# A change to a kernel

A Trainium2 kernel in raw Bass. Each change is traced through the code before it is run; then its result is given, and at the end why.

## The inputs

From the reference program:

~~~python
D_MODEL = 1024
BATCH = 1
SEQ = 256
DEPTH = 2
MLA_HEADS = 4
QK_NOPE_DIM = 128
QK_ROPE_DIM = 64
QK_HEAD_DIM = QK_NOPE_DIM + QK_ROPE_DIM
V_HEAD_DIM = 128
Q_LORA_RANK = 256
KV_LORA_RANK = 128
ROPE_THETA = 10000.0
SB_HEADS = 4
SB_HEAD_DIM = 128
D_FF = 2816
CONV_WIDTH = 3
BLOCK_Q = 128
SUB = 16
N_SUB = BLOCK_Q // SUB
EPS = 1e-6
N_MOD = 6
MLA_WIDTH = MLA_HEADS * V_HEAD_DIM
SB_WIDTH = SB_HEADS * SB_HEAD_DIM
IN_SPLITS = (Q_LORA_RANK, KV_LORA_RANK, QK_ROPE_DIM, SB_WIDTH, SB_WIDTH, SB_WIDTH, D_MODEL, D_MODEL)
D_IN = sum(IN_SPLITS)
IN_SPLIT_POINTS = [sum(IN_SPLITS[:i + 1]) for i in range(len(IN_SPLITS) - 1)]
GRID_W = 64
CTX_LEN = 256
HEAD_DIM = 64
N_HEADS_A = 8
N_KV_A = 2
N_HEADS_B = 8
N_KV_B = 2
BRANCH_WIDTH = 512
CONV_K = 3
WINDOW = 128
Q_BLOCK = 128
N_BRANCH = 3
N_EXPERTS = 16
EXPERT_HIDDEN = 1024
CAPACITY_FACTOR = 2
ROPE_BASE = 10000.0
NEG_INF = -1e30
KV_A = N_KV_A * HEAD_DIM
KV_B = N_KV_B * HEAD_DIM
KV_END = 2 * KV_A + 2 * KV_B
def setup_inputs(seed=0):
    out = dict(first_inputs(seed))
    for name, value in second_inputs(seed + 1).items():
        if name != "x":
            out[name + "_2"] = value
    return out
def setup_inputs(seed=0):
    import zlib
    import numpy as np
    out = dict(_drawn_inputs(seed))
    spreads = {}
    factors = {'g_norm1': 7.918,
     'b_in': 6.365,
     'g_q_lat': 8.0,
     'g_kv_lat': 8.0,
     'g_q_head': 8.0,
     'g_k_head': 8.0,
     'g_norm2': 5.15,
     'b_conv': 5.183,
     'ctx_2': 2.939,
     'g_mix_2': 5.053,
     'g_ffn_2': 17.013,
     'qg_a_2': 38.721,
     'kg_a_2': 37.868,
     'qg_b_2': 50.464,
     'kg_b_2': 58.255,
     'sink_b_2': 8.0}
    for name, (base, spread) in spreads.items():
        noise = np.random.default_rng([zlib.crc32(name.encode()), seed]).standard_normal(out[name].shape)
        drawn = base * np.exp(spread * noise) if base else spread * noise
        out[name] = __import__('jax').numpy.asarray(drawn.astype(out[name].dtype))
    for name, factor in factors.items():
        out[name] = (out[name] * factor).astype(out[name].dtype)
    return out
~~~

## The kernel

This version passes the check below. Parts that the changes do not touch are left out, as marked.

~~~python
from contextlib import ExitStack
import numpy as np
import concourse.bass as bass
from concourse import mybir
F32 = mybir.dt.float32
I32 = mybir.dt.int32
U32 = mybir.dt.uint32
ALU = mybir.AluOpType
ACT = mybir.ActivationFunctionType
AX = mybir.AxisListType.X
P = 128
T = 256
D = 1024
KT = D // P
SLOTS = 6
CH = 4096
EPS = 1e-6
FF = 2816
FT = FF // P
# ... lines 20 to 31 left out
def each(name, n):
    return [(name, i) for i in range(n)]
def shares(phase, site, t=0):
    def part(name, i, js, streams):
        return [(name, 4 * i + j, s) for j in js for s in streams]
    def run(name, tiles, streams):
# ... lines 38 to 44 stand in the diff
        if site == "second":
            return part("own", 7, range(4), (0,))
        if site == "heads":
            return part("own", 8 + t, range(4), (0,))
        c = t // 2
        if site == "up" and c < 2:
            return part("own", 10 + c, half, (0,))
        if site == "up" and c < 10:
            return part("next", c // 2 - 1, (2 * (c % 2) + t % 2,), (0,) if phase == "b0" else (0, 1))
        return []
    both = (0, 1) if phase == "d0" else (0,)
    if site == "a":
        return run("own", (16 + t,), both)
    if phase == "d0":
        if site == "b":
            return run("own", (24 + t,), both)
        if site == "c":
            return run("own", (36 + t,), both)
        return (run("own", range(33, 36), both) if t == 0 else []) + run("next", range(4 * t, 4 * t + 4), both)
    if site == "b":
        return run("own", range(24 + 2 * t, 26 + 2 * t) if t < 6 else (), both)
    if site == "c":
        return run("own", range(36 + 2 * t, 38 + 2 * t) if t < 6 else (), both)
    return []
# ... lines 69 to 123 left out
    return [("htok", 2 * tok) for tok in range(2 if layer else 4)]
def last_turns(layer):
    return [("htok", 2 * tok + 1) for tok in range(2 if layer else 4)]
def plan(phase):
# ... lines 128 to 134 stand in the diff
        out += each("br", 4) + [x for t in range(4, KT) for x in (("gates", t), ("br", t))]
        out += each("out", KT) + [("ss2", 0), ("up", 0), ("upv", 0)] + each("up", FT)[1:]
        out += [("ssx", 0)] * (phase == "b1") + each("down", KT)
    elif phase in ("d0", "d1"):
        layer = int(phase[1])
        out = [("ss1", 0)] + [("ssx", 0)] * layer + dense_jobs(layer) + branch_jobs("b", phase)
# ... lines 141 to 144 left out
    else:
# ... lines 146 to 149 left out
        for e in range(1, GROUP):
            out += [("eg", e), ("eu", e)]
            out += [("cols", 0)] + each("bc", 1 if phase[1] == "1" else 2) if g == 0 and e == 1 else []
            out += [("eh", e - 1), ("ey", e - 1)]
        out += [("eh", GROUP - 1), ("ey", GROUP - 1)] + (each("xs", KT) if g < GROUPS - 1 else [])
        out += each("scat", 2 * KT if phase == "e03" else KT)
        return each("pad", -len(out) % 8) + out
# ... lines 157 to 169 stand in the diff
    if phase[0] == "d":
        nexts = each("next", 4) if phase == "d0" else []
        return [("kv", 0), ("qa", 0), ("qb", 0), ("gatea", 0), ("own", 4), ("wa", 0), ("own", 5), ("gatea", 1), ("gateb", 0),
                ("own", 6), ("wb", 0), ("own", 7), ("gateb", 1), ("own", 8), ("conv", 0), ("conv", 1)] + nexts[:1] + \
            [("conv", 2)] + nexts[1:] + [("gatec", 0), ("wc", 0), ("own", 9), ("own", 10), ("gatec", 1), ("own", 11),
# ... lines 175 to 183 left out
NUMBER = {ph: {x: j for j, x in enumerate(PLANS[ph])} for ph in PHASES}
CONST = {}
ROUND = 12582912.0
TWO_PI = (6.28125, 0.0019350051879882812, 3.019916e-07)
PER = {
# ... lines 189 to 195 stand in the diff
    "b1": {
        "raw_ready": 8, "sq_ready": 18, "norm_log": 3, "root_ready": 6, "h_ready": 24, "act_step": 11,
        "log_ready": 1, "sb_ready": 4, "probs_ready": 8, "conv_ready": 22, "gate_ready": 22, "first_gate": 1,
        "gain_ready": 1, "up_ready": 1, "sum_ready": 2, "h_scaled": 24, "dve_step": 93, "softplus_ready": 1,
# ... lines 200 to 236 left out
NC_FIRST = CONST["window"][0]
NC_BOTH = CONST["rowhalf"][0]
NC_SECOND = NC_BOTH + NC_COLS - NC_FIRST
NC_ROOM = NC_FIRST + 1536
# ... lines 241 to 251 left out
class Book:
    def __init__(self, nc, ctx, per):
        self.nc, self.ctx, self.per = nc, ctx, per
        self.signals, self.engine, self.loop, self.seen, self.totals = [], None, None, {}, {}
    def semaphore(self, name):
        s = Signal(self, name)
        self.signals.append(s)
        return s
# ... lines 260 to 277 left out
class Signal:
    def __init__(self, book, name):
        self.book, self.name = book, name
        self.sem = book.ctx.enter_context(book.nc.semaphore(name))
        self.base = self.taken = self.made = self.all = 0
    def inc(self):
        self.made += 1
        self.all += 1
        return self.sem, 1
    def take(self, n=1):
        self.taken += n
        return self.sem, self.base + self.taken
    def skip(self, n=1):
        self.taken += n
class Rings:
    def __init__(self, nc, ctx):
        self.banks = [ctx.enter_context(nc.psum_tensor(f"bank{b}", [P, 512], F32)) for b in range(8)]
        self.full_sem = [ctx.enter_context(nc.semaphore(f"bank{b}_full")) for b in range(8)]
        self.free_sem = [ctx.enter_context(nc.semaphore(f"bank{b}_free")) for b in range(8)]
        self.slot_full = [ctx.enter_context(nc.semaphore(f"slot{s}_full")) for s in range(SLOTS)]
        self.slot_used = [ctx.enter_context(nc.semaphore(f"slot{s}_used")) for s in range(SLOTS)]
    def phase(self, name):
        self.name = name
        self.job0 = self.chunk0 = 0
        for ph in PHASES[:PHASES.index(name)]:
            self.job0 += len(PLANS[ph]) // 8
            self.chunk0 += CHUNKS[ph]
# ... lines 305 to 307 left out
    def bank(self, job, i=0):
        return self.banks[NUMBER[self.name][job, i] % 8]
    def full(self, job, i=0):
        b, n = self.use(job, i)
        return self.full_sem[b], n
    def free(self, job, i=0):
        b, n = self.use(job, i)
        return self.free_sem[b], n
    def filled(self, job, i=0):
        return self.full_sem[NUMBER[self.name][job, i] % 8], 1
# ... lines 318 to 323 stand in the diff
    def evac(self, job, i=0):
        b, n = self.use(job, i)
        return self.free_sem[b], n + 1
def two_stacks(nc, weights, held, const, par1, par2, c_rows, x_cols, positions, out, per):
    ctx = ExitStack()
    with ctx:
        def sb(name, shape, dt=F32):
            return ctx.enter_context(nc.sbuf_tensor(name, shape, dt))
        book = Book(nc, ctx, per)
        R = Rings(nc, ctx)
        ring = sb("ring", [P, SLOTS, CH])
        cst = sb("cst", [P, NC_ROOM])
# ... lines 336 to 338 left out
        mod_next = sb("mod_next", [P, 48, 2])
        mod = sb("mod", [P, 48, 2])
        gains = sb("gains", [P, KT, 2])
        small = sb("small", [P, 48])
        one1 = sb("one1", [1, P])
        X = sb("X", [P, KT, 2 * T])
# ... lines 345 to 353 left out
        ident, ones, block64 = const_of("ident"), const_of("ones"), const_of("block64")
# ... lines 355 to 367 left out
        def q1(L, name, j=0, w=1):
            at, _ = PAR1[name]
            return pars1[:, L, at + j:at + j + w]
# ... lines 371 to 373 left out
        def area(at, *shape):
            n = int(np.prod(shape))
            assert at + n <= WORK, (at, shape)
            a = work[:, at:at + n]
            if len(shape) == 2:
                a = a.rearrange("p (a b) -> p a b", a=shape[0])
            if len(shape) == 3:
                a = a.rearrange("p (a b c) -> p a b c", a=shape[0], b=shape[1])
            return a
        qf, kf = area(0, 6, T), area(1536, 6, T)
        sq = area(3072, 11, T)
        ms, rs = area(5888, 6, T), area(7424, 6, T)
        sp = area(8960, H1, 384)
        zm = area(10496, H1, 384)
        qsb, ksb = area(12032, H1, T), area(13056, H1, T)
        vmla = area(14080, 2, 512)
        krw, lat = h[:, 0, T:2 * T], h[:, 1:4, T:2 * T]
        latsq = h[:, 4:7, T:2 * T]
        vsb = X[:, 0:4, T:2 * T]
# ... lines 393 to 395 left out
        merged1 = area(8960, KT, T)
        sig1, tmp1 = area(11008, 2, 512), area(12032, 2, 512)
        hid = area(0, FT, T)
        conv1, sg1 = area(5632, 3, 512), area(7168, 2, T)
# ... lines 400 to 406 stand in the diff
        vt2 = area(2048, 4, 256)
        qf2, qb2 = area(3072, 4, 512), area(5120, 4, 512)
        y2 = {"a": qf2, "b": qb2, "c": area(0, 4, 512)}
        y2_first = {**y2, "c": area(3072, 4, 512)}
# ... lines 411 to 465 left out
        def blocks_of(places):
# ... lines 467 to 472 left out
            assert len(out) == CH // 512
            return out
        def weight_mix(n):
            at = (11264, 12800, 11264, 5120, 11264, 5120, 11264)[n]
# ... lines 477 to 494 stand in the diff
        held_in = [ctx.enter_context(nc.semaphore(f"held{n}_in")) for n in range(len(HELD_ALL))]
        vrow = room[:, 512:1536].rearrange("p (a b) -> p a b", a=2)
        posi = area(1280, T).bitcast(I32)
        csig = area(12032, 6, 512)
        craw = area(8960, 3 * D)[0:1]
        ang = area(0, 5, T)
        block = ctx.enter_context(nc.Block())
        @block.sync
# ... lines 503 to 519 stand in the diff
                        sp_.wait_ge(R.slot_used[s], i)
                        sp_.dma_start(ring[:, s, :], weights[bass.ds(i * SLOTS + s, 1)].rearrange("a p c -> (a p) c"))\
                           .then_inc(R.slot_full[s], 16)
            def single(c, arrived):
                s = c % SLOTS
                sp_.wait_ge(R.slot_used[s], c // SLOTS)
                if arrived is None:
                    sp_.dma_start(ring[:, s, :], weights[c]).then_inc(R.slot_full[s], 16)
                    return
                for j in range(4):
                    cols = slice(j * D, (j + 1) * D)
                    sp_.dma_start(ring[:, s, cols], weights[c, :, cols]).then_inc(arrived[j] if j < 3 else R.slot_full[s], 16)
# ... lines 532 to 541 left out
            for a, b in ((0, 4), (4, 7), (7, 8)):
                sp_.wait_ge(*R.evac("scat", b - 1))
                sp_.dma_start(out[:, a:b], X[:, a:b, 0:T]).then_inc(out_done, 16)
            sp_.wait_ge(out_done, 48)
        @block.gpsimd
        def _(pool):
# ... lines 548 to 551 left out
            pool.wait_ge(*R.evac("lat", 3))
# ... lines 553 to 556 left out
            pool.dma_start(X[:, :, T:2 * T], x_cols[:, 1]).then_inc(second_in, 16)
            pool.dma_start(cst[:, NC_BOTH:NC_SECOND], const[:, NC_FIRST:NC_COLS]).then_inc(second_in, 16)
# ... lines 559 to 598 left out
        def _(pe):
            book.start("PE")
            used = []
            def mm(o, l, r, start, stop, signal=None, turn=False):
                ins = nc.tensor.matmul(o, l, r, start=start, stop=stop, is_transpose=True) if turn else \
                    nc.tensor.matmul(o, l, r, start=start, stop=stop)
                if signal is not None:
                    ins.then_inc(*signal)
                elif used:
                    ins.then_inc(R.slot_used[used.pop(0) % SLOTS], 1)
            def product(job, i, groups):
                pe.wait_ge(*R.free(job, i))
                last = len(groups) - 1
                for g, (cols, terms) in enumerate(groups):
                    for n, (l, r) in enumerate(terms):
                        end = n == len(terms) - 1
                        mm(cols, l, r, n == 0, end, R.filled(job, i) if end and g == last else None)
            def turned(job, i, pieces):
                pe.wait_ge(*R.free(job, i))
# ... lines 618 to 621 left out
            def tile_of(c, k, j, w=512):
                return ring[:, c % SLOTS, k * w + j * P:k * w + (j + 1) * P]
            def sumsq(job, nt, each=1):
                pe.wait_ge(*R.free(job))
                bank = R.bank(job)
                for k in range(KT):
                    if k % each == 0:
                        pe.wait_ge(*tile_squared.take())
# ... lines 630 to 633 left out
            def from_h(job, i, c, j, nt, streams=0):
                pe.wait_ge(*R.free(job, i))
                bank = R.bank(job, i)
                for k in range(KT):
                    if streams:
                        pe.wait_ge(*h_ready.take(streams))
                    mm(bank[:, 0:nt], tile_of(c, k, j), h[:, k, 0:nt], k == 0, k == KT - 1,
                       R.filled(job, i) if k == KT - 1 else None)
            def from_raw(job, i, c, j, ready=None):
                pe.wait_ge(*R.free(job, i))
                for k in range(KT):
                    if ready:
# ... lines 646 to 669 stand in the diff
                        pe.wait_ge(*R.evac("lat", 3))
                        product("sslat", 0, [(bank[:, 0:T], [(ones, latsq[:, 0]), (ones, latsq[:, 1])]),
                                             (bank[:, T:512], [(ones, latsq[:, 2])])])
                for i in range(H1):
                    if i == 0:
                        pe.wait_ge(*R.evac("ksb", 3))
                    product("z", i, [(R.bank("z", i)[:, 0:T], [(ksb[:, i, 0:P], qsb[:, i, :])]),
                                     (R.bank("z", i)[:, T:384], [(ksb[:, i, P:T], qsb[:, i, P:T])])])
                pe.wait_ge(*R.loaded(low))
# ... lines 679 to 689 left out
                def head_squares(job, s0, rope):
                    for m in range(2):
                        pe.wait_ge(*R.free(job, m))
# ... lines 693 to 703 left out
                pe.wait_ge(*R.loaded(vs))
# ... lines 705 to 708 left out
                pe.wait_ge(*softplus_ready.take())
                for i in range(H1):
                    bank = R.bank("cum", i)
                    pe.wait_ge(*R.free("cum", i))
# ... lines 713 to 718 left out
                def both_gates(t):
                    cm, cs = R.chunk("gm", t // 4), R.chunk("gs", t // 4)
                    if t % 4 == 0:
                        pe.wait_ge(*R.loaded(cm))
                        pe.wait_ge(*R.loaded(cs))
# ... lines 724 to 729 left out
                for i in range(H1):
                    pe.wait_ge(*sb_ready.take())
                    bank = R.bank("sb_v", i)
                    if i == 0:
                        pe.wait_ge(*R.evac("vsb", 1))
                    pe.wait_ge(*R.free("sb_v", i))
# ... lines 736 to 738 left out
                def two_scores(i0):
                    for i in range(i0, i0 + 4):
                        hd, qt = divmod(i, 2)
                        n = (qt + 1) * P
                        pe.wait_ge(*R.free("s", i))
# ... lines 744 to 771 left out
                wm, ws = R.chunk("wm"), R.chunk("ws")
# ... lines 773 to 849 left out
            def dense(layer):
# ... lines 851 to 974 left out
                for s in range(nt // T):
                    rows = slice(32 * s, 32 * s + 16)
# ... lines 977 to 1010 left out
            def gate_pair(b, t):
# ... lines 1012 to 1019 left out
                first = n == 0
# ... lines 1021 to 1058 left out
            def experts(layer, g):
# ... lines 1060 to 1150 left out
                if last and layer == 0:
# ... lines 1152 to 1154 left out
                    def squares_of(s, tiles):
                        R.phase("d1")
                        job = ("ss1", "ssx")[s]
                        for t in tiles:
                            if t == 0:
                                pe.wait_ge(*R.free(job))
                            pe.wait_ge(*tile_squared.take())
# ... lines 1162 to 1182 left out
            pe.wait_ge(*one_ready.take())
# ... lines 1184 to 1200 left out
        def _(act):
# ... lines 1202 to 1209 left out
            def settle(ins):
                ins.then_inc(*act_step.inc())
                act.wait_ge(*act_step.take())
            def squares(job, nt, signal, tiles=range(KT)):
                for t in tiles:
                    act.wait_ge(*R.evac(job, t))
                    A(h[:, t, 0:nt], X[:, t, 0:nt], ACT.Square).then_inc(*signal.inc())
            def squares_few(layer, nt, tiles):
                room = few[layer].shape[1]
                for t in tiles:
                    act.wait_ge(*R.evac("out", t))
                    if t == room or t > room + 1:
                        act.wait_ge(*square_added.take())
                    A(few[layer][:, t % room, 0:nt], X[:, t, 0:nt], ACT.Square).then_inc(*sq_ready.inc())
            def squares_raw(job, tile0, signal, ready):
                for t in range(KT):
                    act.wait_ge(*R.evac(job, t))
                    A(h[:, t, 0:T], X[:, t, 0:T], ACT.Square).then_inc(*signal.inc())
                    if t == 0:
                        act.wait_ge(*gain_ready.take())
                        A(raw[:, :, T:T + 1], mod[:, tile0:tile0 + KT, 0:1], ACT.Copy)
                    A(raw[:, t, 0:T], X[:, t, 0:T], ACT.Identity, scale=gains[:, t, 0:1]).then_inc(*ready.inc())
            def norm_root(job, r, t):
                act.wait_ge(*R.full(job))
                A(r, R.bank(job)[:, 0:r.shape[1]], ACT.Ln, bias=const_of("eps"), scale=1.0 / D).then_inc(*norm_log.inc())
                act.wait_ge(*norm_log.take())
                settle(A(r, r, ACT.Exp, scale=-0.5))
                A(t, r, ACT.Square).then_inc(*root_ready.inc())
            def root(m, r, t):
                settle(A(r, m, ACT.Ln))
                settle(A(r, r, ACT.Exp, scale=-0.5))
                A(t, r, ACT.Square).then_inc(*root_ready.inc())
            def shifts(tile0, streams):
                for k in range(KT):
                    for s in streams:
                        act.wait_ge(*h_scaled.take())
# ... lines 1246 to 1259 stand in the diff
                    A(latsq[:, j] if j < 3 else sq[:, 10], bank, ACT.Square, bias=q1(L, "b_lat", j)).then_inc(*R.freed("lat", j))
                for job, to in (("qsb", qsb), ("ksb", ksb)):
                    for j in range(4):
                        act.wait_ge(*R.full(job, j))
                        A(to[:, j], R.bank(job, j)[:, 0:T], ACT.Identity, bias=q1(L, "b_" + job, j)).then_inc(*R.freed(job, j))
                    if job == "qsb":
                        act.wait_ge(*R.evac("sslat"))
                        root(ms[:, 0:2], rs[:, 0:2], sq[:, 0:2])
                if L == 0:
                    for n in range(2):
                        act.wait_ge(*angle_ready.take())
                        A(trig[:, n], ang[:, 1 + n], ACT.Sin).then_inc(*angles_done.inc())
# ... lines 1272 to 1275 left out
                A(sp[:, :, :], sp[:, :, :], ACT.Ln, bias=1.0).then_inc(*log_ready.inc())
                for j in range(10):
# ... lines 1278 to 1281 left out
                    A(sq[:, s], bank, ACT.Square).then_inc(*R.freed(job, i))
# ... lines 1283 to 1288 left out
                def both_gates(t):
# ... lines 1290 to 1294 left out
                    A(sig1[:, t % 2, T:512], bank[:, T:512], func, bias=q1(L, "b_gs", t)).then_inc(*R.freed("gates", t))
                act.wait_ge(*sb_ready.take(H1))
                both_gates(0)
                for i in range(H1):
                    act.wait_ge(*R.full("sb_v", i))
                    A(ysb[:, i], R.bank("sb_v", i)[:, 0:T], ACT.Copy).then_inc(*R.freed("sb_v", i))
                for job, i in mla_heads():
                    if job == "gates":
                        if i == 1:
                            both_gates(i)
                        elif i == 2:
# ... lines 1306 to 1308 left out
                            A(sig1[:, :, :], sig1[:, :, :], ACT.Sigmoid).then_inc(*first_gate.inc())
                    elif job == "s":
                        n, u = (i % 2 + 1) * P, i % 4
                        act.wait_ge(*top_ready.take())
                        A(sc1[:, u, 0:n], sc1[:, u, 0:n], ACT.Exp, bias=small[:, 4 + u:5 + u],
                          accum_out=small[:, 8 + u:9 + u]).then_inc(*probs_ready.inc())
                    elif job == "turn":
                        act.wait_ge(*R.full("turn", i))
                        A(pt1[:, i % 2], R.bank("turn", i)[:, 0:384], ACT.Copy).then_inc(*R.freed("turn", i))
                    else:
                        act.wait_ge(*R.full("mla_v", i))
                        A(ymla[:, i], R.bank("mla_v", i)[:, 0:T], ACT.Copy).then_inc(*R.freed("mla_v", i))
# ... lines 1321 to 1327 left out
                for p in range(FT + 1):
                    if p < FT:
                        act.wait_ge(*(R.full("up", p) if p else up_ready.take()))
# ... lines 1331 to 1333 left out
                        for half in range(2):
                            i = half * FT + p
                            ins = A(cv[:, half * T:(half + 1) * T], up_of(p, half), ACT.Identity,
                                    scale=q1(L, "cw", 2 * 2 * FT + i), bias=q1(L, "cb", i))
# ... lines 1338 to 1527 left out
        def _(dve):
            book.start("DVE")
            TS, TT, STT = nc.vector.tensor_scalar, nc.vector.tensor_tensor, nc.vector.scalar_tensor_tensor
            def settle(ins):
                ins.then_inc(*dve_step.inc())
                dve.wait_ge(*dve_step.take())
            def wide(a, n=2):
                return a.unsqueeze(1).to_broadcast([P, n, a.shape[1]])
            def modulate(jobs, junk, front=None):
                for n, (name, t, s) in enumerate(jobs):
                    c = R.chunk(name, t // 4)
                    if n == 0 and front is not None:
                        dve.wait_ge(front, 16)
                    elif n == 0 or jobs[n - 1][1] // 4 != t // 4:
                        dve.wait_ge(*R.loaded(c))
                    row = crow[:, 0] if R.name in ("a0", "b0") or R.name == "b1" and name == "own" else crow[:, 1 + s]
                    to = mod_next if name == "next" else mod
                    tile = ring[:, c % SLOTS, (t % 4) * D:(t % 4 + 1) * D]
                    first = n + 1 < len(jobs) and jobs[n + 1][1] == t
                    ins = STT(junk[:, :] if first else tile, tile, 1.0, row, ALU.mult, ALU.mult, accum_out=to[:, t, s:s + 1])
                    if first:
                        ins.then_inc(*product_done.inc())
                    elif n and jobs[n - 1][1] == t:
                        dve.wait_ge(*product_done.take())
                    if (n == len(jobs) - 1 or jobs[n + 1][1] // 4 != t // 4) and t % 4 == 3:
                        ins.then_inc(R.slot_used[c % SLOTS], 1)
            def biased(b_ada, t0, n):
                settle(TT(mod[:, t0:t0 + n], mod[:, t0:t0 + n], b_ada[:, t0:t0 + n].unsqueeze(2).to_broadcast([P, n, 2]), ALU.add))
            def modulation(b_ada, g, signal=dve_step):
                settle(TT(mod[:, 0:16], mod_next[:, 0:16], b_ada[:, 0:16].unsqueeze(2).to_broadcast([P, 16, 2]), ALU.add))
                gain(g, 8, signal)
            def gain(g, tile0, signal=dve_step):
                settle_to(STT(gains[:, :, :], mod[:, tile0:tile0 + 8], 1.0, g.unsqueeze(2).to_broadcast([P, KT, 2]), ALU.add, ALU.mult), signal)
# ... lines 1561 to 1592 left out
            def add_square(k, nt, ready):
                if k >= 0:
                    dve.wait_ge(*sq_ready.take())
                if k >= 1:
                    dense = R.name[0] == "d"
                    own = few[int(R.name[1])] if dense else h
# ... lines 1599 to 1615 left out
            def first_stack(L):
                if L:
                    norm("ss1", ms[:, 0], rs[:, 0], sq[:, 0], (0,))
                    for j in range(2):
                        dve.wait_ge(*R.full("lat", j))
                        TT(shifted[:, j:j + 1], R.bank("lat", j)[:, T:T + 1], q1(L, "b_lat", j), ALU.add)
                        TT(lat[:, j], R.bank("lat", j)[:, 0:T], rs[:, 0], ALU.mult).then_inc(*R.freed("lat", j))
# ... lines 1623 to 1625 left out
                dve.wait_ge(*R.full("sslat"))
                mean(ms[:, 0], R.bank("sslat")[:, 0:T], 256, "sslat")
                mean(ms[:, 1], R.bank("sslat")[:, T:512], 128, "sslat").then_inc(*R.freed("sslat"))
                dve.wait_ge(*R.evac("sslat"))
# ... lines 1630 to 1633 left out
                for i in range(H1):
                    dve.wait_ge(*R.full("z", i))
                    STT(zm[:, i], R.bank("z", i)[:, 0:384], SC_SB, const_of("past"), ALU.mult, ALU.add).then_inc(*R.freed("z", i))
                dve.wait_ge(*R.evac("z", H1 - 1))
                if L == 0:
                    dve.wait_ge(*angles_done.take(2))
                    settle(TS(trig[:, 1], trig[:, 1], const_of("sign"), None, ALU.mult))
                modulate(shares(R.name, "second"), spent)
                dve.wait_ge(*log_ready.take())
                STT(sp[:, :, :], zm[:, :, :], 0.0, sp[:, :, :], ALU.max, ALU.add).then_inc(*softplus_ready.inc())
# ... lines 1644 to 1661 left out
                for i in range(2):
                    dve.wait_ge(*R.full("vsb", i))
                    TT(X[:, 2 * i:2 * i + 2, T:2 * T], R.bank("vsb", i)[:, :].rearrange("p (a b) -> p a b", a=2),
                       vrow[:, L].rearrange("p (a b) -> p a b", a=2), ALU.add).then_inc(*R.freed("vsb", i))
# ... lines 1666 to 1678 left out
                def scores(i):
# ... lines 1680 to 1682 left out
                    STT(sc1[:, u, 0:n], R.bank("s", i)[:, 0:n], SC_MLA, mask, ALU.mult, ALU.add).then_inc(*R.freed("s", i))
                    dve.wait_ge(*R.evac("s", i))
                    settle(nc.vector.tensor_reduce(small[:, u:u + 1], sc1[:, u, 0:n], AX, ALU.max))
                    TS(small[:, 4 + u:5 + u], small[:, u:u + 1], -1.0, None, ALU.mult).then_inc(*top_ready.inc())
                def normed(i):
# ... lines 1688 to 1690 left out
                    TS(sc1[:, u, 0:n], sc1[:, u, 0:n], small[:, 12 + u:13 + u], None, ALU.mult).then_inc(*probs_normed.inc())
# ... lines 1692 to 1698 left out
                for t in range(KT):
                    dve.wait_ge(*R.full("br", t))
                    if t == 0:
                        dve.wait_ge(*first_gate.take())
                    elif t >= 2:
                        dve.wait_ge(*R.evac("gates", t))
# ... lines 1705 to 1710 stand in the diff
                norm("ss2", ms[:, 0], rs[:, 0], ms[:, 2], (0,))
                firsts = [R.bank(job) for job in ("up", "upv")]
                for n, job in enumerate(("up", "upv")):
                    dve.wait_ge(*R.full(job))
                    nc.vector.tensor_copy(shifted[:, n:n + 1], firsts[n][:, T:T + 1])
# ... lines 1716 to 1748 left out
                if L:
                    dve.wait_ge(second_in, 48)
                    modulation(q2(0, "b_ada", 0, 48), q2(0, "g1", 0, 8))
                    dve.wait_ge(*sq_ready.take(2))
# ... lines 1753 to 1765 left out
            def dense(layer):
# ... lines 1767 to 1883 left out
                rows = 32 * (nt // T) - 16
# ... lines 1885 to 1949 left out
            def settle_to(ins, signal):
                ins.then_inc(*signal.inc())
                dve.wait_ge(*signal.take())
# ... lines 1953 to 1972 left out
            def mix_weights(n):
# ... lines 1974 to 1981 left out
                TT(s4, a12, s2, ALU.subtract).then_inc(*weights_mixed.inc())
            def gate_pair(n, share, nt):
# ... lines 1984 to 1986 left out
                dve.wait_ge(*base_kept.take())
# ... lines 1988 to 1999 left out
                dve.wait_ge(*gates_open.take())
# ... lines 2001 to 2057 left out
            nc.vector.memset(one1[:, :], 1.0).then_inc(*one_ready.inc())
            nc.vector.memset(mod_next[:, :, :], 0.0)
            settle(nc.vector.memset(mod[:, :, :], 0.0))
            R.phase("a0")
            def rows(js):
                for j in js:
                    dve.wait_ge(*c_ready.take())
# ... lines 2065 to 2070 stand in the diff
                modulate(jobs[2:], spent)
            rows((0, 1))
# ... lines 2073 to 2079 stand in the diff
            for L in range(2):
# ... lines 2081 to 2097 stand in the diff
                R.phase(f"d{layer}")
                dense(layer)
                for g in range(GROUPS):
                    R.phase(PASSES[layer][g])
                    experts(layer, g)
# ... lines 2103 to 2114 left out
def chunks_of(i, stack, l):
    out = {}
    def put(name, a):
        out.update({(name, n): c for n, c in enumerate(a)})
    if stack == 1:
        w = i["w_in"][l]
        put("lat", chunked(np.concatenate([w[:, 0:448], w[:, 384:448]], 1), 512))
        for name, a in (("qsb", 448), ("ksb", 960), ("vsb", 1472)):
            put(name, chunked(w[:, a:a + 512], 512))
        uq = i["w_uq"][l].reshape(256, 4, 192)
        uq = np.concatenate([uq[:, :, :128].reshape(256, 512), uq[:, :, 128:].reshape(256, 256)], 1)
        ukv = i["w_ukv"][l].reshape(128, 4, 2, 128).transpose(0, 2, 1, 3).reshape(128, 1024)
        put("low", padded(np.concatenate([chunked(uq, 768), chunked(ukv, 1024)], 2)))
        put("gm", chunked(w[:, 1984:3008], 512))
        put("gs", chunked(w[:, 3008:4032], 512))
        put("wm", chunked(i["w_branch_mla"][l], 1024))
        put("ws", chunked(i["w_branch_sb"][l], 1024))
        put("out", chunked(i["w_out"][l], 512))
        put("up", chunked(i["w_up"][l].reshape(D, 2, 11, 256).transpose(0, 2, 1, 3).reshape(D, 2 * FF), 512))
        put("down", np.concatenate([padded(chunked(i["w_down"][l][a:a + 1024, half:half + 512], 512))
                                    for half in (0, 512) for a in range(0, FF, 1024)]))
        return out
    w, wb = i["w_in_2"][l], i["w_branch_2"][l]
    put("kv", chunked(w[:, 0:512], 512))
    put("qa", chunked(w[:, 512:1024], 512))
    put("qb", chunked(w[:, 1024:1536], 512))
    put("conv", chunked(w[:, 1536:3072].reshape(D, 3, 4, 128)[:, [1, 2, 0]].transpose(0, 2, 1, 3).reshape(D, 1536), 512))
    for n, b in enumerate("abc"):
        put("gate" + b, chunked(w[:, 3072 + n * 1024:3072 + (n + 1) * 1024], 512))
        put("w" + b, chunked(wb[n], 1024))
    put("out", chunked(i["w_out_2"][l], 512))
    return out
def stream(i):
    ada = [np.asarray(a).T.reshape(12, 4, P, D).transpose(0, 2, 1, 3).reshape(12, P, CH) for a in (*i["w_ada"], *i["w_ada_2"])]
    out, kept = [ada[0][0:4]], []
    for phase, l, stack in (("b0", 0, 1), ("b1", 1, 1), ("d0", 0, 2), ("e00", 0, 0), ("d1", 1, 2), ("e10", 1, 0)):
        if stack:
            named = chunks_of(i, stack, l)
            here = 2 * (stack - 1) + l
            named.update({("own", n): c for n, c in enumerate(ada[here])})
            named.update({("next", n): c for n, c in enumerate(ada[here + 1])} if here < 3 else {})
            out.append(np.stack([named[x] for x in CHUNK_PLANS[phase]]))
# ... lines 2157 to 2165 left out
def params(i):
    f = feature_cols
    b = i["b_in"]
    lat = np.concatenate([b[:, 0:448], b[:, 384:448]], 1)
    heads = lambda g: np.concatenate([f(g[:, :128]), f(np.concatenate([g[:, 128:], g[:, 128:]], 1))], -1)
# ... lines 2171 to 2180 left out
def kernel(**inputs):
# ... lines 2182 to 2185 left out
    streamed, kept = stream(i)
# ... lines 2187 to 2200 left out
~~~

## The check

Each version is built for the chip and then run in the instruction-level simulator with its race detector on. The run must end, and the outputs must be finite and agree with the reference within bounds. A version can fail by a data race, a semaphore race, a deadlock, NaN or inf, wrong values, a read of memory that it has not written, or a refusal by the build. The simulator fills memory that was never written with NaN and refuses most reads of bytes that still belong to an earlier tile. The race detector takes semaphore waits and drains, with what follows from them, as order. Queue order serves between TensorE's matmuls and transposes, except in the row-tile case below; on another engine it does not order a compute instruction's write after an earlier compute instruction's read, whatever the distance. It also counts as data races, when nothing orders them, two engines on one PSUM bank and 32-partition quadrant, reads included; two matmuls from different row tiles of one tiling mode into one bank and quadrant; and two Pool instructions in which different Q7 cores both read or both write the same 16 partitions, the cores being counted from each operand's start partition. A wait on an engine's compute instruction covers its earlier compute instructions. Most reads of SBUF or PSUM bytes last written under another tensor's name are refused, padding included.

## Change 1, to the kernel above

~~~diff
--- before.py
+++ after.py
@@ -38,7 +38,10 @@
         return [(name, j, s) for j in tiles for s in streams]
     half = (0, 1) if t % 2 == 0 else (2, 3)
     if phase == "a0":
-        return [x for i in range(4) for x in part("next", i, range(4), (0,))]
+        return [x for i in (2, 3, 0, 1) for x in part("next", i, range(4), (0,))]
+    if phase == "b0" and site in ("first", "second", "heads", "branches"):
+        chunks = {"first": (4, 5), "second": (6,), "heads": (7 + t,), "branches": (9,) if t == 3 else ()}[site]
+        return [x for i in chunks for x in part("own", i, range(4), (0,))]
     if phase[0] == "b":
         if site == "first":
             return [x for i in range(4, 7) for x in part("own", i, range(4), (0,))]
@@ -128,7 +131,9 @@
     if phase == "a0":
         return each("row", 6) + each("pad", 2)
     if phase[0] == "b":
-        out = [("ss1", 0)] + each("lat", 4) + each("qsb", 4) + [("sslat", 0)] + each("ksb", 4) + each("z", 4)
+        out = [("ss1", 0)] + each("lat", 4)
+        out += [("shrow", 0), ("qsb", 0), ("shcol", 0)] + each("qsb", 4)[1:] if phase == "b0" else each("qsb", 4)
+        out += [("sslat", 0)] + each("ksb", 4) + each("z", 4)
         out += each("q", 6) + each("k", 4) + each("vmla", 2) + each("ssq", 2) + each("ssk", 2) + each("vsb", 2)
         out += each("cum", 4) + [("swap", 0), ("swap", 1), ("gates", 0)] + each("sb_v", 4)
         out += mla_heads()
@@ -157,13 +162,18 @@
     return out + each("pad", -len(out) % 8)
 HELD = {"e00": [("gu", 3), ("gu", 6), ("gu", 7)], "e10": [("gu", 3), ("gu", 6), ("gu", 7), ("dn", 0), ("dn", 1)]}
 HELD_ALL = [(phase, x) for phase in ("e00", "e10") for x in HELD[phase]]
+AHEAD = [("next", 2), ("next", 3), ("lat", 0), ("next", 0), ("next", 1), ("qsb", 0)]
 def plan_chunks(phase):
     if phase == "a0":
-        return each("next", 4)
-    if phase[0] == "b":
+        return AHEAD
+    if phase == "b0":
+        out = [("own", 4), ("ksb", 0), ("own", 5), ("low", 0), ("own", 6), ("vsb", 0), ("own", 7), ("own", 8),
+               ("gm", 0), ("gs", 0), ("wm", 0), ("ws", 0), ("own", 9), ("gm", 1), ("gs", 1), ("out", 0), ("out", 1)]
+    elif phase == "b1":
         out = [("lat", 0), ("own", 4), ("qsb", 0), ("own", 5), ("ksb", 0), ("own", 6), ("low", 0), ("own", 7),
                ("vsb", 0), ("own", 8), ("own", 9), ("gm", 0), ("gs", 0), ("wm", 0), ("ws", 0),
                ("gm", 1), ("gs", 1), ("out", 0), ("out", 1)]
+    if phase[0] == "b":
         for c in range(11):
             out += [("up", c)] + ([("own", 10 + c)] if c < 2 else [("next", c // 2 - 1)] if c in (2, 4, 6, 8) else [])
         return out + each("down", 6)
@@ -189,7 +199,7 @@
     "b0": {
         "raw_ready": 8, "angles_done": 2, "sq_ready": 16, "norm_log": 2, "root_ready": 5, "h_ready": 16,
         "act_step": 10, "log_ready": 1, "sb_ready": 4, "probs_ready": 8, "conv_ready": 22, "gate_ready": 22,
-        "first_gate": 1, "gain_ready": 2, "up_ready": 1, "sum_ready": 1, "h_scaled": 16, "dve_step": 108,
+        "first_gate": 1, "gain_ready": 3, "shift_known": 1, "up_ready": 1, "sum_ready": 1, "h_scaled": 16, "dve_step": 106,
         "softplus_ready": 1, "lat_ready": 1, "q_scaled": 1, "k_scaled": 1, "q_ready": 1, "k_ready": 1,
         "top_ready": 8, "probs_normed": 8, "merged_ready": 8, "hid_ready": 22, "angle_ready": 2,
     },
@@ -318,6 +328,8 @@
     def freed(self, job, i=0):
         return self.free_sem[NUMBER[self.name][job, i] % 8], 1
     def chunk(self, name, i=0):
+        if self.name == "b0" and name in ("lat", "qsb"):
+            return AHEAD.index((name, i))
         return self.chunk0 + CHUNK_PLANS[self.name].index((name, i))
     def loaded(self, c):
         return self.slot_full[c % SLOTS], 16 * (c // SLOTS + 1)
@@ -400,7 +412,8 @@
         spent = area(14080, D)
         qsum = area(13568, 512)
         raw = area(11008, KT, T + 1)
-        shifted = small[:, 40:42]
+        shifted = small[:, 40:44]
+        front_raw, shift_row = X[:, :, T:2 * T], area(13568, 512)
         room = cst[:, NC_FIRST:NC_FIRST + 1536]
         trig = room[:, 0:512].rearrange("p (a b) -> p a b", a=2)
         kf2, kg2 = area(0, 2, 512), area(1024, 2, 512)
@@ -477,18 +490,19 @@
             return [area(at + 512 * i, 4, P) for i in range(3)]
         def weight_part(c, j, m, k):
             return ring[:, c % SLOTS, :].rearrange("p (k f) -> p k f", k=8)[:, 4 * k:4 * k + 4, (j + m) * P:(j + m + 1) * P]
-        names = ("weights_mixed", "tokens_mixed", "gates_open", "base_kept", "head_squared", "square_added", "raw_ready", "next_raw", "gain_ready", "up_ready", "matrix_ready", "shift_ready", "picks_ready", "one_ready", "angles_done", "logits_copied", "sq_ready", "tile_squared", "sum_ready", "next_sum", "norm_log", "root_ready", "h_scaled", "h_ready", "act_step", "dve_step", "log_ready", "k_moved",
+        names = ("weights_mixed", "tokens_mixed", "gates_open", "base_kept", "head_squared", "square_added", "raw_ready", "next_raw", "shift_known", "gain_ready", "up_ready", "matrix_ready", "shift_ready", "picks_ready", "one_ready", "angles_done", "logits_copied", "sq_ready", "tile_squared", "sum_ready", "next_sum", "norm_log", "root_ready", "h_scaled", "h_ready", "act_step", "dve_step", "log_ready", "k_moved",
                  "softplus_ready", "lat_ready", "q_scaled", "k_scaled", "sb_ready", "q_ready", "k_ready", "top_ready",
                  "probs_ready", "probs_normed", "merged_ready", "conv_ready", "gate_ready", "hid_ready", "c_ready", "product_done",
                  "angle_ready", "rows_ready", "picked_ready", "egate_ready", "logits_ready", "affinities_ready",
                  "parts_ready", "values_ready", "first_gate", "moved_by_act", "moved_by_dve")
-        (weights_mixed, tokens_mixed, gates_open, base_kept, head_squared, square_added, raw_ready, next_raw, gain_ready, up_ready, matrix_ready, shift_ready, picks_ready, one_ready, angles_done, logits_copied, sq_ready, tile_squared, sum_ready, next_sum, norm_log, root_ready, h_scaled, h_ready, act_step, dve_step, log_ready, k_moved, softplus_ready,
+        (weights_mixed, tokens_mixed, gates_open, base_kept, head_squared, square_added, raw_ready, next_raw, shift_known, gain_ready, up_ready, matrix_ready, shift_ready, picks_ready, one_ready, angles_done, logits_copied, sq_ready, tile_squared, sum_ready, next_sum, norm_log, root_ready, h_scaled, h_ready, act_step, dve_step, log_ready, k_moved, softplus_ready,
          lat_ready, q_scaled, k_scaled, sb_ready, q_ready, k_ready, top_ready, probs_ready, probs_normed,
          merged_ready, conv_ready, gate_ready, hid_ready, c_ready, product_done, angle_ready, rows_ready, picked_ready,
          egate_ready, logits_ready, affinities_ready, parts_ready, values_ready, first_gate, moved_by_act, moved_by_dve) = [book.semaphore(n) for n in names]
         c_in, const_in, par_in, x_in, second_in, pos_in, out_done = [ctx.enter_context(nc.semaphore(n)) for n in (
             "c_in", "const_in", "par_in", "x_in", "second_in", "pos_in", "out_done")]
         front_in = [ctx.enter_context(nc.semaphore(f"front{n}_in")) for n in range(4)]
+        lat_in = ctx.enter_context(nc.semaphore("lat_in"))
         bias_in = ctx.enter_context(nc.semaphore("bias_in"))
         tables_in = ctx.enter_context(nc.semaphore("tables_in"))
         quarter_in = [[ctx.enter_context(nc.semaphore(f"quarter{layer}{n}_in")) for n in range(3)] for layer in range(2)]
@@ -503,17 +517,16 @@
         def _(sp_):
             book.start("SP")
             sp_.dma_start(craw, c_rows).then_inc(c_in, 16)
-            for s in range(SLOTS):
-                if s < 4:
-                    sp_.dma_start(ring[:, s, 0:CH // 2], weights[s, :, 0:CH // 2]).then_inc(front_in[s], 16)
+            for s, half_in in enumerate((front_in[0], front_in[1], lat_in, front_in[2], front_in[3], None)):
+                if half_in is not None:
+                    sp_.dma_start(ring[:, s, 0:CH // 2], weights[s, :, 0:CH // 2]).then_inc(half_in, 16)
                     sp_.dma_start(ring[:, s, CH // 2:CH], weights[s, :, CH // 2:CH]).then_inc(R.slot_full[s], 16)
                 else:
                     sp_.dma_start(ring[:, s, :], weights[s]).then_inc(R.slot_full[s], 16)
-                if s == 1:
+                if s == 0:
                     sp_.dma_start(cst[:, 0:NC_BOTH], const[:, 0:NC_BOTH]).then_inc(const_in, 16)
                     sp_.dma_start(X[:, :, 0:T], x_cols[:, 0]).then_inc(x_in, 16)
-                if s == 4:
-                    sp_.dma_start(cst[:, NC_BOTH:NC_FIRST], const[:, NC_BOTH:NC_FIRST]).then_inc(tables_in, 16)
+            sp_.dma_start(cst[:, NC_BOTH:NC_FIRST], const[:, NC_BOTH:NC_FIRST]).then_inc(tables_in, 16)
             def repeated(first, end):
                 with sp_.Fori(first, end) as i:
                     for s in range(SLOTS):
@@ -646,24 +659,48 @@
                         pe.wait_ge(*ready.take())
                     mm(R.bank(job, i)[:, 0:T + 1], tile_of(c, k, j), raw[:, k], k == 0, k == KT - 1,
                        R.filled(job, i) if k == KT - 1 else None)
+            def unshifted():
+                c = R.chunk("lat")
+                for j in range(4):
+                    pe.wait_ge(*R.free("lat", j))
+                    for k in range(KT):
+                        if j == 0:
+                            if k == 0:
+                                pe.wait_ge(lat_in, 16)
+                            if k == 4:
+                                pe.wait_ge(*R.loaded(c))
+                            pe.wait_ge(*next_raw.take())
+                        mm(R.bank("lat", j)[:, 0:T], tile_of(c, k, j), front_raw[:, k], k == 0, k == KT - 1,
+                           R.filled("lat", j) if k == KT - 1 else None)
+                pe.wait_ge(*shift_known.take())
+                pe.wait_ge(*R.free("shrow"))
+                for k in range(KT):
+                    g = k % 4
+                    mm(R.bank("shrow")[32 * g:32 * g + 32, :], mod[:, k, 0:1].to_broadcast([P, 32]),
+                       ring[:, c % SLOTS, k * 512:(k + 1) * 512], k < 4, k >= 4, R.filled("shrow") if k == KT - 1 else None)
+                used.append(c)
             def first_stack(L):
                 if L == 0:
                     sumsq("ss1", T, 4)
-                pe.wait_ge(*R.loaded(R.chunk("lat")))
-                if L:
+                    unshifted()
+                else:
+                    pe.wait_ge(*R.loaded(R.chunk("lat")))
                     from_raw("lat", 0, R.chunk("lat"), 0, next_raw)
                     sumsum("ss1", qsum[:, 0:T], next_sum)
                     from_raw("lat", 1, R.chunk("lat"), 1)
-                first = 2 if L else 0
-                for j in range(first, 4):
-                    from_h("lat", j, R.chunk("lat"), j, T, 1 if j == first else 0)
-                used.append(R.chunk("lat"))
+                    for j in range(2, 4):
+                        from_h("lat", j, R.chunk("lat"), j, T, 1 if j == 2 else 0)
+                    used.append(R.chunk("lat"))
                 low, vs = R.chunk("low"), R.chunk("vsb")
                 for job in ("qsb", "ksb"):
                     c = R.chunk(job)
                     pe.wait_ge(*R.loaded(c))
                     for j in range(4):
-                        from_h(job, j, c, j, T)
+                        from_h(job, j, c, j, T, 1 if L == j == 0 and job == "qsb" else 0)
+                        if L == j == 0 and job == "qsb":
+                            pe.wait_ge(*R.evac("shrow"))
+                            product("shcol", 0, [(R.bank("shcol")[:, n:n + 1], [(shift_row[:, n * P:(n + 1) * P], ones[:, 0:1])])
+                                                 for n in range(4)])
                     used.append(c)
                     if job == "qsb":
                         bank = R.bank("sslat")
@@ -1246,14 +1283,24 @@
                         A(h[:, k, s * T:(s + 1) * T], h[:, k, s * T:(s + 1) * T], ACT.Identity,
                           bias=mod[:, tile0 + k, s:s + 1]).then_inc(*h_ready.inc())
             def first_stack(L):
+                if L == 0:
+                    act.wait_ge(*gain_ready.take())
+                    for t in range(KT):
+                        A(front_raw[:, t], X[:, t, 0:T], ACT.Identity, scale=gains[:, t, 0:1]).then_inc(*next_raw.inc())
                 norm_root("ss1", rs[:, 0], sq[:, 0])
+                if L == 0:
+                    act.wait_ge(*shift_known.take())
                 shifts(0, (0,))
-                if L:
-                    for j in range(2):
-                        act.wait_ge(*R.evac("lat", j))
-                        A(latsq[:, j], lat[:, j], ACT.Square, bias=shifted[:, j:j + 1])
-                        A(lat[:, j], lat[:, j], ACT.Identity, bias=shifted[:, j:j + 1])
-                for j in range(2 if L else 0, 4):
+                if L == 0:
+                    act.wait_ge(*R.full("shrow"))
+                    A(shift_row[:, :], R.bank("shrow")[:, :], ACT.Copy).then_inc(*R.freed("shrow"))
+                    act.wait_ge(*R.evac("shcol"))
+                for j in range(2 if L else 4):
+                    act.wait_ge(*R.evac("lat", j))
+                    own = lat[:, j] if j < 3 else krw
+                    A(latsq[:, j] if j < 3 else sq[:, 10], own, ACT.Square, bias=shifted[:, j:j + 1])
+                    A(own, own, ACT.Identity, bias=shifted[:, j:j + 1])
+                for j in range(2 if L else 4, 4):
                     act.wait_ge(*R.full("lat", j))
                     bank = R.bank("lat", j)[:, 0:T]
                     A(lat[:, j] if j < 3 else krw, bank, ACT.Identity, bias=q1(L, "b_lat", j))
@@ -1705,6 +1752,7 @@
                     TT(tmp1[:, t % 2], R.bank("br", t)[:, :], sig1[:, t % 2], ALU.mult).then_inc(*R.freed("br", t))
                     dve.wait_ge(*R.evac("br", t))
                     TT(merged1[:, t], tmp1[:, t % 2, 0:T], tmp1[:, t % 2, T:512], ALU.add).then_inc(*merged_ready.inc())
+                    modulate(shares(R.name, "branches", t), spent)
                 biased(q1(L, "b_ada", 0, 48), 16, 24)
                 gain(q1(L, "g2", 0, 8), 32, gain_ready)
                 residual("out", 16, 1, sum_ready)
@@ -2065,6 +2113,8 @@
                     TT(crow[:, j // 2, 512 * (j % 2):512 * (j % 2) + 512], R.bank("row", j)[:, :], csig[:, j], ALU.mult)\
                         .then_inc(*R.freed("row", j))
                 dve.wait_ge(*R.evac("row", js[-1]))
+            def wide_bias(t0, n):
+                return q1(0, "b_ada", t0, n).unsqueeze(2).to_broadcast([P, n, 2])
             def chunk_sums(i):
                 jobs = shares("a0", "")[4 * i:4 * i + 4]
                 modulate(jobs[:2], spent, front_in[i])
@@ -2073,7 +2123,6 @@
             chunk_sums(0)
             rows((2, 3))
             chunk_sums(1)
-            chunk_sums(2)
             dve.wait_ge(par_in, 16)
             dve.wait_ge(x_in, 16)
             dve.wait_ge(const_in, 16)
@@ -2081,17 +2130,24 @@
                 book.enter(f"b{L}")
                 R.phase(f"b{L}")
                 if L == 0:
+                    settle(TT(mod[:, 8:16], mod_next[:, 8:16], wide_bias(8, 8), ALU.add))
+                    gain(q1(0, "g1", 0, 8), 8, gain_ready)
                     rooted("ss1", ms[:, 0], rs[:, 0], sq[:, 0])
-                    R.phase("a0")
-                    chunk_sums(3)
-                    settle(nc.vector.memset(small[:, 0:1], 0.0))
-                    modulation(q1(0, "b_ada", 0, 48), q1(0, "g1", 0, 8))
-                    R.phase("b0")
                     apply_root(rs[:, 0], (0,))
                     R.phase("a0")
+                    chunk_sums(2)
+                    chunk_sums(3)
+                    R.phase("b0")
+                    settle_to(TT(mod[:, 0:8], mod_next[:, 0:8], wide_bias(0, 8), ALU.add), shift_known)
+                    for j in range(4):
+                        dve.wait_ge(*R.full("lat", j))
+                        TT(lat[:, j] if j < 3 else krw, R.bank("lat", j)[:, 0:T], rs[:, 0], ALU.mult).then_inc(*R.freed("lat", j))
+                    R.phase("a0")
                     rows((4, 5))
+                    R.phase("b0")
+                    dve.wait_ge(*R.full("shcol"))
+                    STT(shifted, R.bank("shcol")[:, 0:4], 1.0 / 32, q1(0, "b_lat", 0, 4), ALU.mult, ALU.add).then_inc(*R.freed("shcol"))
                     dve.wait_ge(tables_in, 16)
-                    R.phase("b0")
                 first_stack(L)
                 book.leave(f"b{L}")
             for layer in range(2):
~~~

### Trace

1. Hunks in order.
- `shares`: a0 order becomes (2,3,0,1). b0 spreads `own` 4..9, and adds a "branches" site at t == 3.
- `plan`: b0 gains `shrow` and `shcol` around `qsb` 0.
- `plan_chunks`: `AHEAD` has six chunks for a0; `lat` and `qsb` leave the b0 list.
- `PER`: `gain_ready` 3, `shift_known` 1, `dve_step` 106.
- `chunk`: b0 `lat` and `qsb` come from `AHEAD`.
- Buffers: `shifted` is 4 wide; `front_raw` is X's second half; `shift_row` is area 13568..14079.
- Semaphores: `shift_known` and `lat_in`.
- SP: six front loads, half semaphores on slots 0, 1, 2, 3, 4, tables last.
- PE: `unshifted`, `shrow`, `shcol`.
- ACT: writes `front_raw` and `shift_row`, and finishes four lat tiles.
- DVE: modulate in branches, `wide_bias`, new prologue; `chunk_sums(2)` moves, and the settled memset of `small[:, 0:1]` goes.

2. Chunk shares. a0 phase: `("next", 2)` is index 0, `("next", 3)` is 1, `("next", 0)` is 3, `("next", 1)` is 4. `chunk_sums(0)` covers t = 8..11 in slot 0 and `chunk_sums(1)` t = 12..15 in slot 1. `chunk_sums(2)` covers t = 0..3 in slot 3 with `front_in[2]`, and `chunk_sums(3)` t = 4..7 in slot 4 with `front_in[3]`. SP assigns exactly those semaphores. The half semaphore covers columns 0..2047, which are two tiles, and `jobs[2:]` waits for the slot's full count. This closes.

3. Banks in b0. ss1 0, lat 1..4, shrow 5, qsb 0 in 6, shcol 7, qsb 1..3 in 0, 1, 2, sslat 3. ACT frees shrow after its copy and PE waits `R.evac("shrow")` before shcol. DVE frees lat from `R.full("lat", j)`. The chain is: shift_known, then PE shrow, ACT copy, PE shcol, DVE `shifted`, ACT squares. Does ACT wait on something behind itself? It waits for `h_scaled` from `apply_root`, which DVE issues before `shift_known`. No cycle appears.

4. shrow arithmetic. k = 0..3 start quadrants 0..3, and k = 4..7 add to the same quadrants. The Trainium skill's PSUM page puts the zero region at bank × quadrants written, so `start` for g = 1 does not clear g = 0. Each 32-row output starts at 0, 32, 64 or 96, a legal column tile; all use the same 128 rows, so there are no different row tiles. Summing 128 rows with `ones` gives 32 times the total, and `1.0 / 32` undoes it. This closes.

5. Buffers. `front_raw` is read by PE through lat 3, and the pool's load of X's second half follows `pool.wait_ge(*R.evac("lat", 3))`, signalled by DVE after `full`. `shift_row` overlies `csig[:, 3]`, which `rows((2, 3))` has already read. `ksb` reaches 14080 and overlaps it too; ACT writes `ksb` after `R.evac("shcol")`, which follows PE's reads. This closes.

6. Counts. `dve_step` loses three: the memset and both settles of `modulation`. It gains one, `settle(TT(mod[:, 8:16]...))`. 108 − 3 + 1 = 106. `gain_ready` gains one, giving 3. `next_raw` gains 8 increments and 8 takes, since the takes are under `j == 0`. `tile_squared` is also consumed in b0 without an entry in its PER row, so a missing entry need not be an error; the Book's base handling is left out.

7. The removed memset. Before, the order was `chunk_sums(3)`, `settle(nc.vector.memset(small[:, 0:1], 0.0))`, `modulation(...)`. The value 0.0 in `small` has no printed reader there. What the block supplied was a wait on a DVE instruction behind the STTs, and so on all their writes, before `modulation` read `mod_next`.

8. Does another wait replace it for the first new read? Issue order on DVE is now:
- `chunk_sums(0)` with t = 8..11;
- `rows((2, 3))`, ending in `dve.wait_ge(*R.evac("row", 3))`;
- `chunk_sums(1)`, four STTs with `accum_out=to[:, t, s:s + 1]`, t = 12..15 of `mod_next`;
- waits on `par_in`, `x_in`, `const_in`;
- `settle(TT(mod[:, 8:16], mod_next[:, 8:16], wide_bias(8, 8), ALU.add))`.

The evac wait covers t = 8..11. For t = 12..15, each job has one stream, so `first` is False and `product_done` is never used. The only increment is the last STT's `slot_used[1]`, which SP consumes. The three waits are for DMAs that do not depend on these STTs. The line numbers run without a gap from 2073 to 2081, apart from the loop header. `book.enter` is not printed, but it likely holds no `dve_step` wait.

9. Does queue order serve? The Trainium skill's VectorE page warns that the DRAIN does not make a same-engine read-after-write safe, and that a semaphore between them does. The detector counts waits and drains. So STT t = 15 writes `mod_next[:, 15, 0]` and the next DVE compute instruction reads it with nothing between: a data race on SBUF, on every schedule.

10. The second read. `chunk_sums(2)` and `chunk_sums(3)` write t = 0..7, then `settle_to(TT(mod[:, 0:8], mod_next[:, 0:8], ...), shift_known)` reads them. The waits inside are for DMA semaphores only, and `settle_to` waits after the TT. The same race occurs again. The branches site differs: t == 3 writes mod tiles 36..39, and the `R.evac("br", t)` waits of t = 4..7 cover them before `biased`.

11. Host order. `stream` still begins `out, kept = [ada[0][0:4]], []` and no hunk touches it. Chunks 0..3 are then ada chunks 0..3 in old order, followed by b0's list, which lacks `lat` and `qsb`. The kernel takes chunk 0 as next 2, chunk 2 as lat, chunk 5 as qsb. Chunk 2 really holds ada chunk 2, chunk 5 ksb. Values would be wrong, and the stream is two chunks short of the kernel's numbering (4 + 17 against 6 + 17 before the common tail). Lines 2157 to 2165 and the allocation of `weights` are left out. Whether the shortfall is refused while building or met as a late load out of bounds cannot be told.

12. ACT's `A(own, own, ...)` follows a read of `own` with no wait between, a possible further hazard of the same class.

13. Ranking. The unordered `mod_next` read occurs in the prologue, before any late load and before outputs are compared. The misordered stream would give wrong values or a bounds failure afterwards, unless the build meets the short tensor first. The forecast is a data race on `mod_next`, with the bounds error as the main rival.

Verdict before the run: it fails with a data race (chance of passing: 3 in 100).

### Result

The version failed with a data race.

~~~text
RaceCondition: Single-core race (core 0)
READ(mod_next) without proper synchronization with prior op WRITE(mod_next) which is DVE instruction #12, but this READ is only synchronized with DVE instructions through #11.
Prior Instruction I-11060 : DVE TensorScalarPtr wait:S[front1_in]>=16 out=[dt.float32@ring_set+4096:[[24576, 128], [1, 1024]], dt.float32@mod_next_set+24:[[96, 128], [1, 1]]] in=[dt.float32@ring_set+4096:[[24576, 128], [1, 1024]], 1, dt.float32@crow_set:[[3072, 128], [1, 1024]]] op0=AluOpType.mult reverse0=False op1=AluOpType.mult reverse1=False apply_transpose=False is_tensor_scalar_addr=False is_scalar_tensor_tensor=True is_tensor_tensor_scan=False negate_second_output=False 
Current Instruction I-11068 : DVE TensorTensor wait:S[const_in]>=16 out=[dt.float32@mod_set+16:[[96, 128], [1, 16]]] in=[dt.float32@mod_next_set+16:[[96, 128], [1, 16]], dt.float32@pars1_set+8:[[550, 128], [1, 8], [0, 2]]] op=AluOpType.add  update:S[dve_step]++1
~~~

## Trying a fix

Step 8 found it: DVE #12 is the t = 12 STT (`front1_in`, `mod_next_set+24`), and the TT is ordered only through #11. Moving each `rows` behind the sums supplies the wait, for step 10 too. Step 11's stream, a bank-4 deadlock and `latsq` are mended as well.

~~~diff
--- before.py
+++ after.py
@@ -705,5 +705,5 @@
                     if job == "qsb":
                         bank = R.bank("sslat")
-                        pe.wait_ge(*R.evac("lat", 3))
+                        pe.wait_ge(*R.evac("qsb", 0))
                         product("sslat", 0, [(bank[:, 0:T], [(ones, latsq[:, 0]), (ones, latsq[:, 1])]),
                                              (bank[:, T:512], [(ones, latsq[:, 2])])])
@@ -2122,6 +2122,6 @@
             rows((0, 1))
             chunk_sums(0)
+            chunk_sums(1)
             rows((2, 3))
-            chunk_sums(1)
             dve.wait_ge(par_in, 16)
             dve.wait_ge(x_in, 16)
@@ -2138,4 +2138,5 @@
                     chunk_sums(2)
                     chunk_sums(3)
+                    rows((4, 5))
                     R.phase("b0")
                     settle_to(TT(mod[:, 0:8], mod_next[:, 0:8], wide_bias(0, 8), ALU.add), shift_known)
@@ -2143,7 +2144,4 @@
                         dve.wait_ge(*R.full("lat", j))
                         TT(lat[:, j] if j < 3 else krw, R.bank("lat", j)[:, 0:T], rs[:, 0], ALU.mult).then_inc(*R.freed("lat", j))
-                    R.phase("a0")
-                    rows((4, 5))
-                    R.phase("b0")
                     dve.wait_ge(*R.full("shcol"))
                     STT(shifted, R.bank("shcol")[:, 0:4], 1.0 / 32, q1(0, "b_lat", 0, 4), ALU.mult, ALU.add).then_inc(*R.freed("shcol"))
@@ -2203,5 +2201,6 @@
 def stream(i):
     ada = [np.asarray(a).T.reshape(12, 4, P, D).transpose(0, 2, 1, 3).reshape(12, P, CH) for a in (*i["w_ada"], *i["w_ada_2"])]
-    out, kept = [ada[0][0:4]], []
+    lead = {**chunks_of(i, 1, 0), **{("next", n): c for n, c in enumerate(ada[0])}}
+    out, kept = [np.stack([lead[x] for x in AHEAD])], []
     for phase, l, stack in (("b0", 0, 1), ("b1", 1, 1), ("d0", 0, 2), ("e00", 0, 0), ("d1", 1, 2), ("e10", 1, 0)):
         if stack:
~~~

The final evac wait of each `rows` covers the earlier STTs; no count changes. `rows((4, 5))` now frees banks 4 and 5 before DVE awaits lat 3, whose matmuls need bank 4. `evac("qsb", 0)` covers ACT's `latsq` writes, which DVE's lat release no longer covers. `lead` restores 6 + 17 chunks. The risk is in `next_raw` bookkeeping across phases, the pool's lat wait, and ACT's in-place lat update. Passing is somewhat likelier than not. Chance of passing: 62 in 100.

The patched version passed the check.

The pass confirms the patch as a whole: the unordered `mod_next` reads are cured. It was not run on a chip. No run tested the bank-4, `latsq` or `lead` hunks alone, and the deadlock rests partly on the left-out `use`. The waits are real order. Given up: rows 2 and 3 leave their banks only after `chunk_sums(1)`, and in b1, where `R.evac("lat", 3)` sufficed, `sslat` now waits for ACT's first `qsb`.

## Why change 1 failed

The rule comes from the message and the check: queue order alone does not order a DVE read after a DVE write. Before the change, the settled memset of `small[:, 0:1]` did: the wait on its increment covered the STTs ahead of it.

The Trainium skill's VectorE page measured stale reads between consecutive DVE ops, while one intervening op removed them. So the named t = 12 pair, with three STTs between, is likely safe on a chip. The t = 15 result, read by the next DVE instruction, is exposed to harm unless the DMA waits happen to cover it (not run).

The trace in hindsight. Steps 7 to 9 decided it. Step 3 is false: "No cycle appears". Rows 4 and 5 hold banks 4 and 5. PE's lat 3 needs bank 4, freed in `rows((4, 5))`, but DVE first waits `R.full("lat", j)` through j = 3: a likely deadlock (not run; `use` is left out). The patched version moves the rows earlier.

The trace also missed that `latsq` is now written after DVE frees lat 3, so PE's `R.evac("lat", 3)` no longer covers the `sslat` read; the patched version waits `R.evac("qsb", 0)`, in both layers.

Step 10's second read is covered by the moved `rows((4, 5))`. Step 11's stream fault is real, and `lead` removes it. Step 12's lines remain and passed. The failing version reached the detector, so the build did not refuse the short stream; whether a late load would have gone out of bounds stays open.

To carry over. When a seemingly useless settled instruction is removed or code around it is reordered, list every earlier same-engine read and write its wait covered and find the wait or drain that now orders each later access that conflicts with one of them. When evacuations move later or to another engine, recheck who frees each bank and which other writes the old free signal covered.
